# A change to a kernel

A Trainium2 kernel in Tile. Each change is traced through the code before it is run; then its result is given, and at the end why.

## The inputs

From the reference program:

~~~python
D_MODEL = 1024
BATCH = 1
SEQ = 256
DEPTH = 2
HEAD_DIM = 64
A_HEADS = 6
A_KV_HEADS = 2
B_HEADS = 6
C_HEADS = 4
C_KV_HEADS = 2
MIX_WIDTH = HEAD_DIM * (A_HEADS + B_HEADS + C_HEADS)
PROJ_WIDTHS = (A_HEADS * HEAD_DIM, A_KV_HEADS * HEAD_DIM, A_KV_HEADS * HEAD_DIM,
               B_HEADS * HEAD_DIM, B_HEADS * HEAD_DIM, B_HEADS * HEAD_DIM,
               C_HEADS * HEAD_DIM, C_KV_HEADS * HEAD_DIM, C_KV_HEADS * HEAD_DIM)
PROJ_WIDTH = sum(PROJ_WIDTHS)
ROPE_THETA = 10000.0
GRID_W = 64
Q_BLOCK = 128
DILATED_PATTERNS = ((128, 1), (512, 4), (2048, 16))
LOCAL_HALF_WINDOW = 128
LOCAL_BLOCK = 128
PEER_HEADS = 8
N_KEYS = 128
N_EXPERTS = N_KEYS * N_KEYS
PEER_TOPK = 16
PEER_DK = 128
PEER_CHUNK = 128
NORM_EPS = 1e-6
NEG_INF = -1e30
ATTN_SCALE = HEAD_DIM ** -0.5
kernel_name = "hybrid_parallel_heads_peer_encoder"
_drawn_inputs = setup_inputs
def setup_inputs(seed: int = 0) -> dict:
    key = jax.random.key(seed)
    ks = jax.random.split(key, 12)
    f32 = jnp.float32
    nrm = lambda k, shape: jax.random.normal(k, shape, dtype=f32)
    return {
        "x": nrm(ks[0], (BATCH, SEQ, D_MODEL)),
        "attn_norm": 1.0 + 0.02 * nrm(ks[1], (DEPTH, D_MODEL)),
        "w_in": nrm(ks[2], (DEPTH, D_MODEL, PROJ_WIDTH)) * D_MODEL ** -0.5,
        "qk_gain": 1.0 + 0.02 * nrm(ks[3], (DEPTH, 3, 2, HEAD_DIM)),
        "sink_logits": 0.5 * nrm(ks[4], (DEPTH, C_HEADS)),
        "out_norm": 1.0 + 0.02 * nrm(ks[5], (DEPTH, MIX_WIDTH)),
        "w_out": nrm(ks[6], (DEPTH, MIX_WIDTH, D_MODEL)) * MIX_WIDTH ** -0.5,
        "ffn_norm": 1.0 + 0.02 * nrm(ks[7], (DEPTH, D_MODEL)),
        "peer_wq": nrm(ks[8], (DEPTH, D_MODEL, PEER_HEADS * PEER_DK)) * D_MODEL ** -0.5,
        "peer_keys": nrm(ks[9], (DEPTH, PEER_HEADS, 2, N_KEYS, PEER_DK // 2)) * (PEER_DK // 2) ** -0.5,
        "peer_u": nrm(ks[10], (DEPTH, N_EXPERTS, D_MODEL)) * D_MODEL ** -0.5,
        "peer_v": nrm(ks[11], (DEPTH, N_EXPERTS, D_MODEL)) * PEER_HEADS ** -0.5,
    }
def setup_inputs(seed=0):
    import zlib
    import numpy as np
    out = dict(_drawn_inputs(seed))
    spreads = {}
    factors = {'sink_logits': 8.0}
    for name, (base, spread) in spreads.items():
        noise = np.random.default_rng([zlib.crc32(name.encode()), seed]).standard_normal(out[name].shape)
        drawn = base * np.exp(spread * noise) if base else spread * noise
        out[name] = __import__('jax').numpy.asarray(drawn.astype(out[name].dtype))
    for name, factor in factors.items():
        out[name] = (out[name] * factor).astype(out[name].dtype)
    return out
~~~

## The kernel

This version passes the check below. Parts that the changes do not touch are left out, as marked.

~~~python
import math
from contextlib import ExitStack
import concourse.bass as bass
import concourse.tile as tile
from concourse import mybir
from concourse._compat import with_exitstack
F32 = mybir.dt.float32
I32 = mybir.dt.int32
BF = mybir.dt.bfloat16
U32 = mybir.dt.uint32
AF = mybir.ActivationFunctionType
OP = mybir.AluOpType
# ... lines 13 to 22 stand in the diff
C_ID = 0
C_IO = 128
C_BB = 144
C_BC = 656
C_TAB = 1168
C_END = 1680
class Meter:
    def __init__(self, engine, base, column):
        self.engine, self.base, self.column, self.spent = engine, base, column, 0.0
    def __getattr__(self, name):
        f = getattr(self.engine, name)
        def issue(*args, **kw):
            n = 0
            for a in (*args, *kw.values()):
                shape = getattr(a, "shape", None)
                if shape is not None:
                    n = max(n, math.prod(shape[1:]))
            self.spent += self.base + self.column * n
            return f(*args, **kw)
# ... lines 42 to 50 stand in the diff
    cp = ctx.enter_context(tc.tile_pool(name="cp", bufs=1))
# ... lines 52 to 58 stand in the diff
    def slab(name):
        return wp.tile([128, 2048], F32, tag="w8", name=name)
    def bank(tag, name):
        return pa.tile([128, 512], F32, tag=tag, name=name)
# ... lines 63 to 85 stand in the diff
        for i in tiles:
            t = slab(f"{name}{l}_{i}")
            for z in range(parts):
                cs = slice(z * (2048 // parts), (z + 1) * (2048 // parts))
                nc.sync.dma_start(t[:, cs], src[l, i, :, cs])
            dst.setdefault(l, []).append(t)
    def w_kv(l, k, c0, n):
        if n == 256:
            return WKV[l][2].rearrange("p (k c) -> p k c", k=8)[:, k, :]
        i = (0 if c0 == 0 else 3) + k // 4
        return WKV[l][i].rearrange("p (k c) -> p k c", k=4)[:, k % 4, :]
    def w_qi(l, k, c):
        return WQI[l][2 * c + k // 4].rearrange("p (k c) -> p k c", k=4)[:, k % 4, :]
    def w_o(l, m, z):
# ... lines 100 to 126 stand in the diff
        h = sp.tile([128, n], F32, tag="rs_h", name=f"{name}_h")
        r = sp.tile([128, n], F32, tag=tag, name=f"{name}_r")
        dve.tensor_scalar(t, a.bitcast(I32), 1, None, OP.logical_shift_right)
        dve.tensor_scalar(h, a, -0.5, None, OP.mult)
        dve.tensor_scalar(t, t, -1.0, float(0x5F3759DF), OP.mult, OP.add)
        src = t.bitcast(F32)
        for _ in range(3):
            if n == 1:
                dve.scalar_tensor_tensor(out=w, in0=src, scalar=h[:, 0:1], in1=src, op0=OP.mult, op1=OP.mult)
            else:
                dve.tensor_tensor(out=w, in0=src, in1=src, op=OP.mult)
                dve.tensor_tensor(out=w, in0=w, in1=h, op=OP.mult)
            dve.scalar_tensor_tensor(out=r, in0=w, scalar=1.5, in1=src, op0=OP.add, op1=OP.mult)
            src = r
        return r
    def rms_of(src, name, tag="rs_r"):
        sq = big(f"{name}_sq")
        ss = sp.tile([128, 2], F32, tag="ss", name=f"{name}_ss")
# ... lines 145 to 159 stand in the diff
    def norm_h(l, b):
        h = big(f"hT{l}{b}")
        HT[l, b] = h.rearrange("p (k t) -> p k t", k=8)
        def ev(j0, m, p):
# ... lines 164 to 172 stand in the diff
        t2 = big(f"{name}_t2")
        a1 = t1[:, :nh * 64].rearrange("p (h d) -> p h d", d=64)
# ... lines 175 to 192 stand in the diff
                for z in range(2):
# ... lines 194 to 202 stand in the diff
    def proj_kv(l, b, pieces=KCH):
        if (l, b) not in KRAW:
# ... lines 205 to 255 stand in the diff
        if p < 6:
            return 1, [(2 * (p - 3) + s, 2 + 2 * (p - 3) + s) for s in range(2)]
        return 2, [(p - 6 + 2 * s, 8 + s) for s in range(2)]
    KTILE = [0, 0, 0, 1, 2, 3, 4, 4]
    H2, H2T = {}, {}
    GROUPS = ((0, 3), (3, 6), (6, 8))
# ... lines 262 to 272 stand in the diff
                pr = 2 * g + i
                for s in range(2):
                    pe.matmul(SC[g][s][:, i * 256:(i + 1) * 256], QT[s * 64:(s + 1) * 64, pr, :],
                                     KT[s * 64:(s + 1) * 64, KTILE[pr], :], start=True, stop=True)
        def softmax(g):
            P = PR[g] = big(f"P{l}{b}{g}").rearrange("p (j k) -> p j k", j=4)
            m = sp.tile([128, 4], F32, tag="am", name=f"m{l}{b}{g}")
            nm = sp.tile([128, 4], F32, tag="anm", name=f"nm{l}{b}{g}")
            ls = sp.tile([128, 4], F32, tag="als", name=f"l{l}{b}{g}")
            src = {}
            for i in range(2):
                kind, _ = pair_info(2 * g + i)
                for s in range(2):
                    j = 2 * i + s
                    sv = SC[g][s][:, i * 256:(i + 1) * 256]
# ... lines 288 to 298 left out
            dve.tensor_scalar(nm, m, -1.0, None, OP.mult)
            for j in range(4):
                nc.scalar.activation(P[:, j, :], src[j], AF.Exp, bias=nm[:, j:j + 1], scale=1.0,
                                     accum_out=ls[:, j:j + 1])
            es = None
            if g == 3:
                es = sp.tile([128, 4], F32, tag="aes", name=f"es{l}{b}")
                dve.tensor_tensor(out=es, in0=SK, in1=nm, op=OP.add)
                nc.scalar.activation(es, es, AF.Exp)
            SM[g] = ls, es
        def divide(g):
            P = PR[g]
            ls, es = SM[g]
# ... lines 312 to 326 stand in the diff
            hds = []
            for i in range(2):
                kind, hd = pair_info(2 * g + i)
                hds += [(h % 2, 3 * kind + h // 2, vh, 2 * i + s) for s, (h, vh) in enumerate(hd)]
            lo = [a for a in hds if a[0] == 0]
            hi = [a for a in hds if a[0] == 1]
            for pair in zip(lo, hi):
                for t in range(2):
                    for o, mt, vh, j in pair:
# ... lines 336 to 342 stand in the diff
                if a >= e:
                    continue
                src = mix[a // 4][:, a % 4:a % 4 + e - a, :]
                dve.tensor_tensor(out=mT[:, a:e, :], in0=src,
# ... lines 347 to 445 stand in the diff
        EF[l, b] = sp.tile([128, 128], F32, tag="ef", name=f"ef{l}{b}", bufs=1)
        GATE[l, b] = sp.tile([128, 8, 16], F32, tag="gate", name=f"gate{l}{b}")
# ... lines 448 to 487 stand in the diff
        pos = sp.tile([128, 2, 16], U32, tag="rpos", name=f"rpos{nm}")[:, :n]
        FX = {}
        for hh in range(n):
            yield from top16(*[(val[:, p, hh, :], idx[:, p, hh, :], sS[:, p, hh * 128:(hh + 1) * 128], scr[:, p, :])
                               for p in range(2)])
            FX[hh] = sp.tile([128, 2, 16, 16], BF, tag="fx", name=f"fx{nm}{hh}")
            for p in range(2):
                nc.scalar.activation(FX[hh][:, p], idx[:, p, hh, :].unsqueeze(2).to_broadcast([128, 16, 16]),
                                     AF.Copy, scale=128.0 if p == 0 else 1.0)
            c = sp.tile([128, 112], F32, tag="rc", name=f"rc{nm}{hh}")
            dve.tensor_tensor(out=c[:, :64].rearrange("p (a b) -> p a b", a=4),
                                    in0=val[:, 0, hh, 0:4].unsqueeze(2).to_broadcast([128, 4, 16]),
                                    in1=val[:, 1, hh, :].unsqueeze(1).to_broadcast([128, 4, 16]), op=OP.add)
# ... lines 501 to 507 stand in the diff
        aw = sp.tile([128, 2, 16], F32, tag="aw", name=f"aw{nm}")[:, :n]
        ab = sp.tile([128, 2, 2, 16], BF, tag="ab", name=f"ab{nm}")[:, :, :n]
# ... lines 510 to 551 stand in the diff
        t = ROW[l, b, s] = slab(f"uv{l}{b}{s}")
        nc.gpsimd.indirect_dma_start(out=t, out_offset=None, in_=uv_rows[l],
                                     in_offset=bass.IndirectOffsetOnAxis(ap=EI[l, b, s // 16][:, s % 16:s % 16 + 1], axis=0))
    def dots(l, b, s):
        t = ROW[l, b, s]
        nc.vector.scalar_tensor_tensor(out=t[:, :1024], in0=t[:, :1024], scalar=1.0, in1=H2[l, b], op0=OP.mult,
# ... lines 558 to 576 stand in the diff
            dve.tensor_tensor(out=xs, in0=xs, in1=ACC[l, b][z], op=OP.add)
            if l == L - 1:
                nc.sync.dma_start(out[b * 128:(b + 1) * 128, z * 512:(z + 1) * 512], xs)
# ... lines 580 to 607 stand in the diff
    nc.sync.dma_start(GA, gains[0])
# ... lines 609 to 697 stand in the diff
    p = np.arange(128)
    con = np.zeros((128, C_END), np.float32)
# ... lines 700 to 704 left out
    tab = np.zeros((128, 2, 4, 64), np.float32)
# ... lines 706 to 731 left out
def kernel(x, attn_norm, w_in, qk_gain, sink_logits, out_norm, w_out, ffn_norm, peer_wq, peer_keys,
# ... lines 733 to 736 left out
    A = [np.asarray(t) for t in (x, attn_norm, w_in, qk_gain, sink_logits, out_norm, w_out, ffn_norm,
                                 peer_wq, peer_keys, peer_u, peer_v)]
    x, attn_norm, w_in, qk_gain, sink_logits, out_norm, w_out, ffn_norm, peer_wq, peer_keys, peer_u, peer_v = A
    L = w_in.shape[0]
# ... lines 741 to 748 left out
    wkv = np.concatenate([ka, kb, kc, va, vb, vc], axis=2)
    wkv = np.concatenate([slabs(wkv[:, :, :512], 512, 4), slabs(wkv[:, :, 512:768], 256, 8),
                          slabs(wkv[:, :, 768:], 512, 4)], axis=1)
    wqi = slabs(np.concatenate([heads(qa, [0, 3, 1, 4, 2, 5]), qb, heads(qc, [0, 2, 1, 3])], axis=2), 512, 4)
    uv = [np.concatenate([peer_u[l], peer_v[l]], axis=1) for l in range(2)]
    keys = peer_keys.transpose(0, 2, 4, 1, 3).reshape(L, 128, 8, 128)
    gains = np.concatenate([attn_norm.reshape(L, 8, 128).transpose(0, 2, 1),
                            out_norm.reshape(L, 8, 128).transpose(0, 2, 1),
                            ffn_norm.reshape(L, 8, 128).transpose(0, 2, 1)], axis=2)
    e = np.arange(64)
    swA, sw1 = e ^ 16, e ^ 32
    g = qk_gain.reshape(L, 6, 64)
    gs = np.concatenate([g[:, 0:2][:, :, swA], g[:, 2:][:, :, sw1]], axis=1)
    qkg = np.concatenate([g, gs], axis=1).reshape(L, 768)
# ... lines 763 to 769 stand in the diff
    for name, a in arrays.items():
        a = np.ascontiguousarray(a)
        feeds[f"in_{name}_dram"] = a
        args.append(nc.dram_tensor(f"in_{name}_dram", a.shape, mybir.dt.from_np(a.dtype), kind="ExternalInput").ap())
    args.append(nc.dram_tensor("out_0_dram", (256, 1024), F32, kind="ExternalOutput").ap())
# ... lines 775 to 778 left out
~~~

## The check

Each version is built for the chip and then run in the instruction-level simulator with its race detector on. The run must end, and the outputs must be finite and agree with the reference within bounds. A version can fail by a data race, a semaphore race, a deadlock, NaN or inf, wrong values, a read of memory that it has not written, or a refusal by the build. The simulator fills memory that was never written with NaN and refuses most reads of bytes that still belong to an earlier tile. Tile gives a tile its slot at its first write; tiles of one tag take their slots in the order in which the code first writes them, while other ready work may be reordered; a deadlock over slots is found when the kernel is built.

## Change 1, to the kernel above

~~~diff
--- before.py
+++ after.py
@@ -13,10 +13,12 @@
 AX = mybir.AxisListType
 PSUM = bass.MemoryType.PSUM
 NEG = -3.0e38
-N8 = 15
-DVE_SHARE = 1.15
-PE_SHARE = 0.72
-N4 = 9
+N8 = 16
+N4 = 10
+NPS = 6
+DVE_SHARE = 1.0
+PE_SHARE = 0.75
+AHEAD = 11
 EPS = 1e-6
 NKV = 1280
 NK = 640
@@ -42,9 +44,9 @@
         return issue
 @with_exitstack
 def tile_trunk(ctx: ExitStack, tc: tile.TileContext, x, wkv, wq_in, w_out, wq, keys, uv0, uv1,
-               cons, qkg, sinks, gains, ffn_gain, out):
+               cons, qkg, sinks, gains, out):
     nc = tc.nc
-    dve = Meter(nc.vector, 0.09, 1 / 960)
+    dve = Meter(nc.vector, 0.15, 1 / 960)
     pe = Meter(nc.tensor, 0.0, 4 / 2400)
     L = wkv.shape[0]
     ctx.enter_context(tc.manual_schedule())
@@ -52,7 +54,7 @@
     wp = ctx.enter_context(tc.tile_pool(name="wp", bufs=N8))
     t4 = ctx.enter_context(tc.tile_pool(name="t4", bufs=N4))
     sp = ctx.enter_context(tc.tile_pool(name="sp", bufs=2))
-    pp = ctx.enter_context(tc.tile_pool(name="pp", bufs=4, space=PSUM))
+    pp = ctx.enter_context(tc.tile_pool(name="pp", bufs=NPS, space=PSUM))
     pa = ctx.enter_context(tc.tile_pool(name="pa", bufs=1, space=PSUM))
     def big(name):
         return t4.tile([128, 1024], F32, tag="t4", name=name)
@@ -63,23 +65,20 @@
     def ps(name):
         return pp.tile([128, 512], F32, tag="ps", name=name)
     X = cp.tile([128, 2, 1024], F32, name="X")
-    CON = cp.tile([128, C_END - C_BB], F32, name="CON")
+    CON = cp.tile([128, C_TAB - C_BB], F32, name="CON")
     CI = cp.tile([128, C_BB], F32, name="CI")
     ident = CI[:, C_ID:C_ID + 128]
     iota = CI[:, C_IO:C_IO + 16]
     biasB = CON[:, 0:512].rearrange("p (b k) -> p b k", b=2)
     biasC = CON[:, 512:1024].rearrange("p (b k) -> p b k", b=2)
-    tab = CON[:, 1024:1536].rearrange("p (b t d) -> p b t d", b=2, t=4)
     iox = cp.tile([128, 16, 16], BF, name="iox")
     ones = cp.tile([128, 1], F32, name="ones")
     dve.memset(ones, 1.0)
     KT = cp.tile([128, 5, 256], F32, name="KT")
     V = cp.tile([128, 2, NK], F32, name="V")
     KEYS = cp.tile([128, 8, 128], F32, name="KEYS")
-    FG = cp.tile([128, 1024], F32, name="FG")
     GA = cp.tile([128, 24], F32, name="GA")
     SK = cp.tile([128, 4], F32, name="SK")
-    RT = cp.tile([128, 2, 2, 6, 64], F32, name="RT")
     QT = cp.tile([128, 8, 128], F32, name="QT")
     WKV, WQI, WO, WQ = {}, {}, {}, {}
     def load(src, dst, l, name, tiles, parts=1):
@@ -100,27 +99,37 @@
         return WO[l][m // 2].rearrange("p (m c) -> p m c", m=2)[:, m % 2, z * 512:(z + 1) * 512]
     def w_q(l, k, h):
         return WQ[l][h // 2].rearrange("p (k c) -> p k c", k=8)[:, k, (h % 2) * 128:(h % 2) * 128 + 128]
-    QG = {}
+    QG, TAB, RT = {}, {}, {}
     def load_small(l):
         if l:
             nc.sync.dma_start(GA, gains[l])
         g = QG[l] = big(f"qkg{l}")
         nc.sync.dma_start(g[:, :768], qkg[l].partition_broadcast(128))
+        t = big(f"tab{l}")
+        nc.sync.dma_start(t[:, :512], cons[:, C_TAB:])
+        TAB[l] = t[:, :512].rearrange("p (b t d) -> p b t d", b=2, t=4)
     def load_late(l):
         nc.sync.dma_start(KEYS, keys[l])
         nc.sync.dma_start(SK, sinks[l].partition_broadcast(128))
-        nc.sync.dma_start(FG, ffn_gain[l].partition_broadcast(128))
     def rope_tables(l):
         gv = QG[l][:, :768].rearrange("p (w s d) -> p w s d", w=2, s=6)
         for b in range(2):
+            t = big(f"rt{l}{b}")
+            r = RT[l, b] = t[:, :768].rearrange("p (w s d) -> p w s d", w=2, s=6)
             for m in range(3):
                 for w in range(2):
                     t = 2 * (m > 0) + w
                     dve.tensor_tensor(
-                        out=RT[:, b, w, 2 * m:2 * m + 2, :], in0=gv[:, w, 2 * m:2 * m + 2, :],
-                        in1=tab[:, b, t:t + 1, :].to_broadcast([128, 2, 64]), op=OP.mult)
-                    dve.tensor_scalar(RT[:, b, w, 2 * m, :], RT[:, b, w, 2 * m, :],
-                                            0.125, None, OP.mult)
+                        out=r[:, w, 2 * m:2 * m + 2, :], in0=gv[:, w, 2 * m:2 * m + 2, :],
+                        in1=TAB[l][:, b, t:t + 1, :].to_broadcast([128, 2, 64]), op=OP.mult)
+                    dve.tensor_scalar(r[:, w, 2 * m, :], r[:, w, 2 * m, :], 0.125, None, OP.mult)
+    room = [NPS]
+    def take(n):
+        while room[0] < n:
+            yield 1
+        room[0] -= n
+    def give(n):
+        room[0] += n
     def rsqrt(a, n, name, tag="rs_r"):
         t = sp.tile([128, n], I32, tag="rs_i", name=f"{name}_i")
         w = sp.tile([128, n], F32, tag="rs_w", name=f"{name}_w")
@@ -145,15 +154,19 @@
         for z in range(2):
             nc.scalar.activation(sq[:, z * 512:(z + 1) * 512], src[:, z * 512:(z + 1) * 512], AF.Square,
                                  scale=1.0 / 32, accum_out=ss[:, z:z + 1])
+        yield 1
         dve.tensor_scalar(ss[:, 0:1], ss[:, 0:1], ss[:, 1:2], EPS, OP.add, OP.add)
         return rsqrt(ss[:, 0:1], 1, name, tag)
     def transposes(src, n, dst_evac, name):
         for j0 in range(0, n, 4):
             m = min(4, n - j0)
+            yield from take(1)
             p = ps(f"{name}_{j0}")
             for j in range(m):
                 pe.transpose(p[:, j * 128:(j + 1) * 128],
                                     src[:, (j0 + j) * 128:(j0 + j + 1) * 128], ident)
+            yield 2
+            give(1)
             dst_evac(j0, m, p[:, :m * 128].rearrange("p (j t) -> p j t", t=128))
     HT = {}
     RH = {}
@@ -164,9 +177,10 @@
             dve.tensor_tensor(out=HT[l, b][:, j0:j0 + m, :], in0=p,
                                     in1=GA[:, j0:j0 + m].unsqueeze(2).to_broadcast([128, m, 128]),
                                     op=OP.mult)
-        transposes(X[:, b, :], 8, ev, f"hTp{l}{b}")
-        RH[l, b] = rms_of(X[:, b, :], f"h{l}{b}", f"rh{b}")
-    def qk_rope(raw, h0, nh, groups, b, name):
+        yield from transposes(X[:, b, :], 8, ev, f"hTp{l}{b}")
+        RH[l, b] = yield from rms_of(X[:, b, :], f"h{l}{b}", f"rh{b}")
+        yield 0
+    def qk_rope(raw, h0, nh, groups, rt, name):
         cs = slice(h0 * 64, (h0 + nh) * 64)
         rawv = raw[:, cs].rearrange("p (h d) -> p h d", d=64)
         t1 = big(f"{name}_t1")
@@ -175,18 +189,18 @@
         a2 = t2[:, :nh * 64].rearrange("p (h d) -> p h d", d=64)
         nc.scalar.activation(t1[:, :nh * 64], raw[:, cs], AF.Square, scale=0.125)
         ss = sp.tile([128, nh], F32, tag="qss", name=f"{name}_ss")
-        yield
+        yield 1
         dve.tensor_reduce(out=ss, in_=a1, axis=AX.X, op=OP.add)
         dve.tensor_scalar(ss, ss, EPS, None, OP.add)
-        yield
+        yield 0
         r = rsqrt(ss, nh, f"{name}_r")
-        yield
+        yield 0
         dve.tensor_tensor(out=rawv, in0=rawv, in1=r.unsqueeze(2).to_broadcast([128, nh, 64]),
                                 op=OP.mult)
-        yield
+        yield 0
         for f, n, s in groups:
             dve.tensor_tensor(out=a1[:, f:f + n, :], in0=rawv[:, f:f + n, :],
-                                    in1=RT[:, b, 0, s:s + 1, :].to_broadcast([128, n, 64]), op=OP.mult)
+                                    in1=rt[:, 0, s:s + 1, :].to_broadcast([128, n, 64]), op=OP.mult)
             q = 2 if s < 2 else 1
             e = 32 // q
             for c in range(q):
@@ -194,9 +208,9 @@
                     o = c * 32 + z * e
                     i = c * 32 + (1 - z) * e
                     dve.tensor_tensor(out=a2[:, f:f + n, o:o + e], in0=rawv[:, f:f + n, i:i + e],
-                                            in1=RT[:, b, 1, s:s + 1, o:o + e].to_broadcast([128, n, e]),
+                                            in1=rt[:, 1, s:s + 1, o:o + e].to_broadcast([128, n, e]),
                                             op=OP.mult)
-            yield
+            yield 0
         dve.tensor_tensor(out=rawv, in0=a1, in1=a2, op=OP.add)
     KRAW = {}
     KCH = ((0, 512), (512, 256), (768, 512))
@@ -205,51 +219,59 @@
             KRAW[l, b] = big(f"kraw{l}{b}")
         raw = KRAW[l, b]
         for c0, n in pieces:
+            yield from take(1)
             p = ps(f"pkv{l}{b}{c0}")
             for k in range(8):
                 pe.matmul(p[:, :n], HT[l, b][:, k, :], w_kv(l, k, c0, n), start=(k == 0), stop=(k == 7))
                 if k % 2 == 1:
-                    yield
+                    yield int(k == 7)
             r = RH[l, b][:, 0:1]
+            give(1)
             if c0 == 0:
                 nc.scalar.activation(raw[:, :512], p, AF.Copy, scale=r)
-                yield
-                yield from qk_rope(raw, 0, 8, ((0, 2, 1), (2, 6, 3)), b, f"kr{l}{b}")
+                yield from qk_rope(raw, 0, 8, ((0, 2, 1), (2, 6, 3)), RT[l, b], f"kr{l}{b}")
             elif c0 == 512:
                 nc.scalar.activation(raw[:, 512:640], p[:, :128], AF.Copy, scale=r)
                 nc.scalar.activation(V[:, b, :128], p[:, 128:256], AF.Copy, scale=r)
-                yield
-                yield from qk_rope(raw, 8, 2, ((0, 2, 5),), b, f"ks{l}{b}")
+                yield from qk_rope(raw, 8, 2, ((0, 2, 5),), RT[l, b], f"ks{l}{b}")
             else:
                 nc.scalar.activation(V[:, b, 128:], p, AF.Copy, scale=r)
-            yield
+            yield 0
     def keys_t(l, b, j0, j1):
+        yield from take(1)
         p = ps(f"kT{l}{b}{j0}")[:, :(j1 - j0) * 128]
         for j in range(j0, j1):
             pe.transpose(p[:, (j - j0) * 128:(j - j0 + 1) * 128],
                                 KRAW[l, b][:, j * 128:(j + 1) * 128], ident)
+        yield 1
+        give(1)
         nc.scalar.activation(KT[:, j0:j1, b * 128:(b + 1) * 128], p.rearrange("p (j t) -> p j t", t=128), AF.Copy)
     QRAW = {}
     def proj_q(l, b):
         raw = QRAW[l, b] = big(f"qraw{l}{b}")
         for c in range(2):
+            yield from take(1)
             p = ps(f"pq{l}{b}{c}")
             for k in range(8):
                 pe.matmul(p, HT[l, b][:, k, :], w_qi(l, k, c),
                                  start=(k == 0), stop=(k == 7))
-                if k == 7:
-                    nc.scalar.activation(raw[:, c * 512:(c + 1) * 512], p, AF.Copy, scale=RH[l, b][:, 0:1])
-                yield
+                yield int(k == 7)
+            give(1)
+            nc.scalar.activation(raw[:, c * 512:(c + 1) * 512], p, AF.Copy, scale=RH[l, b][:, 0:1])
     def rope_q(l, b):
         raw = QRAW[l, b]
-        yield from qk_rope(raw, 0, 16, ((0, 6, 0), (6, 6, 2), (12, 4, 4)), b, f"qr{l}{b}")
-        yield
+        yield from qk_rope(raw, 0, 16, ((0, 6, 0), (6, 6, 2), (12, 4, 4)), RT[l, b], f"qr{l}{b}")
+        yield 0
     def queries_t(l, b):
         raw = QRAW[l, b]
-        def ev(j0, m, p):
-            nc.scalar.activation(QT[:, j0:j0 + m, :], p, AF.Copy)
-        transposes(raw, 8, ev, f"qT{l}{b}")
-        yield
+        for j0 in (0, 4):
+            yield from take(1)
+            p = ps(f"qT{l}{b}{j0}")
+            for j in range(4):
+                pe.transpose(p[:, j * 128:(j + 1) * 128], raw[:, (j0 + j) * 128:(j0 + j + 1) * 128], ident)
+            yield 1
+            give(1)
+            nc.scalar.activation(QT[:, j0:j0 + 4, :], p.rearrange("p (j t) -> p j t", t=128), AF.Copy)
     def pair_info(p):
         if p < 3:
             return 0, [(p + 3 * s, s) for s in range(2)]
@@ -262,11 +284,14 @@
     RF = {}
     def attn(l, b, filler=None):
         idle = filler is not None
+        if not idle:
+            yield from take(2)
         mix = [(bank(f"acc{z}", f"mix{l}{b}{z}") if idle else ps(f"mix{l}{b}{z}")).rearrange("p (m q) -> p m q", m=4)
                for z in range(2)]
         mT = big(f"mT{l}{b}").rearrange("p (m q) -> p m q", m=8)
         sq = big(f"msq{l}{b}").rearrange("p (m q) -> p m q", m=8)
-        SC, PR, PTT, SM = {}, {}, {}, {}
+        SC, PR, PTT, SM, RAW, RM = {}, {}, {}, {}, {}, {}
+        put = set()
         def scores(g):
             SC[g] = [ps(f"sc{l}{b}{g}{s}") for s in range(2)]
             for i in range(2):
@@ -312,15 +337,21 @@
             if es is not None:
                 dve.tensor_tensor(out=ls, in0=ls, in1=es, op=OP.add)
             dve.reciprocal(ls, ls)
-            dve.tensor_tensor(out=P, in0=P, in1=ls.unsqueeze(2).to_broadcast([128, 4, 256]),
-                                    op=OP.mult)
+            if idle:
+                dve.tensor_tensor(out=P, in0=P, in1=ls.unsqueeze(2).to_broadcast([128, 4, 256]), op=OP.mult)
+            else:
+                for j in range(4):
+                    nc.scalar.activation(P[:, j, :], P[:, j, :], AF.Copy, scale=ls[:, j:j + 1])
         def values(g):
             P = PR[g]
             PT = big(f"PT{l}{b}{g}").rearrange("p (t j q) -> p t j q", t=2, j=4)
             for t in range(2):
+                yield from take(1)
                 p = ps(f"pt{l}{b}{g}{t}")
                 for j in range(4):
                     pe.transpose(p[:, j * 128:(j + 1) * 128], P[:, j, t * 128:(t + 1) * 128], ident)
+                yield 1
+                give(1)
                 nc.scalar.activation(PT[:, t, :, :], p.rearrange("p (j q) -> p j q", j=4), AF.Copy)
             PTT[g] = PT
         def pv(g):
@@ -336,7 +367,6 @@
                         pe.matmul(mix[mt // 4][o * 64:o * 64 + 64, mt % 4, :], V[:, t, vh * 64:(vh + 1) * 64],
                                          PTT[g][:, t, j, :], start=(t == 0), stop=(t == 1),
                                          skip_group_check=True)
-        RM = {}
         def leave(g):
             m0, m1 = GROUPS[g]
             for a, e in ((m0, min(m1, 4)), (max(m0, 4), m1)):
@@ -347,99 +377,119 @@
                                         in1=GA[:, 8 + a:8 + e].unsqueeze(2).to_broadcast([128, e - a, 128]),
                                         op=OP.mult)
                 nc.scalar.activation(sq[:, a:e, :], src, AF.Square)
+        def norm_sum(g):
+            m0, m1 = GROUPS[g]
+            yield from take(1)
+            t = ps(f"mss{l}{b}{g}")
+            for m in range(m0, m1):
+                pe.matmul(t[:, 0:1], sq[:, m, :], ones, start=(m == m0), stop=(m == m1 - 1))
+            yield 2
+            give(1)
+            ss = sp.tile([128, 1], F32, tag="mss", name=f"mssb{l}{b}{g}")
+            dve.tensor_scalar(ss, t[:, 0:1], 1.0 / (128 * (m1 - m0)), EPS, OP.mult, OP.add)
+            RM[g] = rsqrt(ss, 1, f"mr{l}{b}{g}")
+            yield 0
+        def add(g, z, p):
+            xs = X[:, b, z * 512:(z + 1) * 512]
+            dve.scalar_tensor_tensor(out=xs, in0=p, scalar=RM[g][:, 0:1], in1=xs, op0=OP.mult, op1=OP.add)
+        def product(g, z):
+            m0, m1 = GROUPS[g]
+            p = ps(f"wo{l}{b}{g}{z}")
+            for m in range(m0, m1):
+                pe.matmul(p, mT[:, m, :], w_o(l, m, z), start=(m == m0), stop=(m == m1 - 1))
+            return p
         def project(g):
-            m0, m1 = GROUPS[g]
-            if idle and g == 0:
-                pw = pa.tile([128, 1024], F32, tag="hm", name=f"wo{l}{b}{g}")
-                pz = [pw[:, 0:512], pw[:, 512:1024]]
-            else:
-                pz = [ps(f"wo{l}{b}{g}{z}") for z in range(2)]
-            def norm():
-                t = ps(f"mss{l}{b}{g}")
-                for m in range(m0, m1):
-                    pe.matmul(t[:, 0:1], sq[:, m, :], ones, start=(m == m0), stop=(m == m1 - 1))
-                ss = sp.tile([128, 1], F32, tag="mss", name=f"mssb{l}{b}{g}")
-                dve.tensor_scalar(ss, t[:, 0:1], 1.0 / (128 * (m1 - m0)), EPS, OP.mult, OP.add)
-                return rsqrt(ss, 1, f"mr{l}{b}{g}")
-            if g == 2:
-                r = norm()
+            yield from norm_sum(g)
             for z in range(2):
-                for m in range(m0, m1):
-                    pe.matmul(pz[z], mT[:, m, :], w_o(l, m, z),
-                                     start=(m == m0), stop=(m == m1 - 1))
-                if g < 2 and z == 0:
-                    r = norm()
-                yield
+                yield from take(1)
+                p = product(g, z)
+                yield 2
+                give(1)
+                add(g, z, p)
+                yield 0
+        def front(g):
+            while g > 1 and g - 2 not in put:
+                yield 1
+            yield from take(2)
+            scores(g)
+            yield 2
+            give(2)
+            softmax(g)
+            yield 2
+            divide(g)
+            yield 1
+            yield from values(g)
+        def back():
+            for g in range(4):
+                while g not in PTT:
+                    yield 1
+                pv(g)
+                put.add(g)
+                yield 2
+                if g:
+                    leave(g - 1)
+                    if g == 3:
+                        give(2)
+                    yield 1
+                    yield from project(g - 1)
+        def chain_idle():
+            scores(0)
+            softmax(0)
+            scores(1)
+            softmax(1)
+            divide(0)
+            steps(filler, 4)
+            rest(keys_t(l, 1, 4, 5))
+            rest(filler)
+            rest(values(0))
+            scores(2)
+            divide(1)
+            softmax(2)
+            pv(0)
+            rest(values(1))
+            scores(3)
+            divide(2)
+            softmax(3)
+            pv(1)
+            rest(values(2))
+            leave(0)
+            divide(3)
+            p0 = [product(0, z) for z in range(2)]
+            rest(norm_sum(0))
             for z in range(2):
-                xs = X[:, b, z * 512:(z + 1) * 512]
-                dve.scalar_tensor_tensor(out=xs, in0=pz[z], scalar=r[:, 0:1], in1=xs,
-                                               op0=OP.mult, op1=OP.add)
-        def wait(n):
-            if idle:
-                steps(filler, n)
-        scores(0)
-        yield
-        softmax(0)
-        yield
-        scores(1)
-        yield
-        softmax(1)
-        yield
-        divide(0)
-        wait(4)
-        yield
+                add(0, z, p0[z])
+            pv(2)
+            rest(values(3))
+            leave(1)
+            p1 = [product(1, 0)]
+            rest(norm_sum(1))
+            pv(3)
+            leave(2)
+            p1.append(product(1, 1))
+            for z in range(2):
+                add(1, z, p1[z])
+            rest(norm_sum(2))
+            for z in range(2):
+                add(2, z, product(2, z))
         if idle:
-            keys_t(l, 1, 4, 5)
-        values(0)
-        scores(2)
-        yield
-        divide(1)
-        softmax(2)
-        yield
-        pv(0)
-        values(1)
-        scores(3)
-        yield
-        divide(2)
-        softmax(3)
-        yield
-        pv(1)
-        values(2)
-        yield
-        leave(0)
-        divide(3)
-        yield
-        yield from project(0)
-        pv(2)
-        values(3)
-        yield
-        leave(1)
-        yield
-        p1 = project(1)
-        next(p1)
-        yield
-        pv(3)
-        yield
-        leave(2)
-        yield
-        yield from p1
-        yield from project(2)
+            chain_idle()
+        else:
+            yield from side_by_side(*[front(g) for g in range(4)], back())
         h2t = big(f"h2T{l}{b}").rearrange("p (k t) -> p k t", k=8)
         H2T[l, b] = h2t
         def ev(j0, m, p):
             dve.tensor_tensor(out=h2t[:, j0:j0 + m, :], in0=p,
                                     in1=GA[:, 16 + j0:16 + j0 + m].unsqueeze(2).to_broadcast([128, m, 128]),
                                     op=OP.mult)
-        transposes(X[:, b, :], 8, ev, f"h2Tp{l}{b}")
-        yield
-        RF[l, b] = rms_of(X[:, b, :], f"f{l}{b}", f"rf{b}")
-        yield
+        yield from transposes(X[:, b, :], 8, ev, f"h2Tp{l}{b}")
+        RF[l, b] = yield from rms_of(X[:, b, :], f"f{l}{b}", f"rf{b}")
+        yield 0
     def mixer_in(l, b):
-        H2[l, b] = pa.tile([128, 1024], F32, tag="hm", name=f"h2p{l}{b}")
-        for z in range(2):
-            hs = slice(z * 512, (z + 1) * 512)
-            dve.scalar_tensor_tensor(out=H2[l, b][:, hs], in0=X[:, b, hs], scalar=RF[l, b][:, 0:1],
-                                           in1=FG[:, hs], op0=OP.mult, op1=OP.mult)
+        h2 = H2[l, b] = big(f"h2{l}{b}")
+        def ev(j0, m, p):
+            nc.scalar.activation(h2[:, j0 * 128:(j0 + m) * 128].rearrange("p (j t) -> p j t", t=128), p, AF.Copy,
+                                 scale=RF[l, b][:, 0:1])
+        yield from transposes(H2T[l, b].rearrange("p k t -> p (k t)"), 8, ev, f"h2p{l}{b}")
     BEST, EF, EI, DOT, DONE, GATE, ACT = {}, {}, {}, {}, {}, {}, {}
     def route_alloc(l, b):
         BEST[l, b] = sp.tile([128, 8, 16], F32, tag="best", name=f"best{l}{b}")
@@ -448,40 +498,44 @@
     def top16(*lists):
         for val, idx, src, scr in lists:
             dve.max(out=val[:, 0:8], in_=src)
-        yield
+        yield 0
         for val, idx, src, scr in lists:
             dve.match_replace(out=scr, in_to_replace=val[:, 0:8], in_values=src, imm_value=NEG)
-        yield
+        yield 0
         for val, idx, src, scr in lists:
             dve.max(out=val[:, 8:16], in_=scr)
-        yield
+        yield 0
         for val, idx, src, scr in lists:
             dve.max_index(out=idx[:, 0:8], in_max=val[:, 0:8], in_values=src)
-        yield
+        yield 0
         for val, idx, src, scr in lists:
             dve.max_index(out=idx[:, 8:16], in_max=val[:, 8:16], in_values=scr)
-        yield
+        yield 0
     def route(l, b, h0, n):
         nm = f"{l}{b}{h0}"
+        yield from take(1)
         pq = ps(f"rq{nm}")
         for hh in range(n):
             h = h0 + hh
             for k in range(8):
                 pe.matmul(pq[:, hh * 128:(hh + 1) * 128], w_q(l, k, h),
                                  H2T[l, b][:, k, :], start=(k == 0), stop=(k == 7))
-            yield
+            yield int(hh == n - 1)
         q2 = sp.tile([128, 256], F32, tag="q2", name=f"q2{nm}", bufs=1)
+        give(1)
         nc.scalar.activation(q2[:, :n * 128], pq[:, :n * 128], AF.Copy)
-        yield
+        yield from take(2)
         sS = sp.tile([128, 2, 256], F32, tag="sS", name=f"sS{nm}", bufs=1)
         pk = [ps(f"rs{nm}{p}") for p in range(2)]
         for hh in range(n):
             for p in range(2):
                 pe.matmul(pk[p][:, hh * 128:(hh + 1) * 128], q2[p * 64:(p + 1) * 64, hh * 128:(hh + 1) * 128],
                                  KEYS[p * 64:(p + 1) * 64, h0 + hh, :], start=True, stop=True)
+        yield 1
+        give(2)
         for p in range(2):
             nc.scalar.activation(sS[:, p, :n * 128], pk[p][:, :n * 128], AF.Copy, scale=RF[l, b][:, 0:1])
-        yield
+        yield 1
         val = sp.tile([128, 2, 2, 16], F32, tag="rval", name=f"rv{nm}")[:, :, :n]
         idx = sp.tile([128, 2, 2, 16], U32, tag="ridx", name=f"ri{nm}")[:, :, :n]
         scr = sp.tile([128, 2, 128], F32, tag="rscr", name=f"rscr{nm}", bufs=1)
@@ -501,7 +555,7 @@
             dve.tensor_tensor(out=c[:, 64:].rearrange("p (a b) -> p a b", a=12),
                                     in0=val[:, 0, hh, 4:16].unsqueeze(2).to_broadcast([128, 12, 4]),
                                     in1=val[:, 1, hh, 0:4].unsqueeze(1).to_broadcast([128, 12, 4]), op=OP.add)
-            yield
+            yield 0
             yield from top16((BEST[l, b][:, h0 + hh, :], pos[:, hh, :], c, scr[:, 0, :112]))
         ia = sp.tile([128, 2, 16], I32, tag="ia", name=f"ia{nm}")[:, :n]
         ib = sp.tile([128, 2, 16], I32, tag="ib", name=f"ib{nm}")[:, :n]
@@ -510,42 +564,42 @@
         dve.tensor_scalar(ia, pos.bitcast(I32), 4, None, OP.logical_shift_right)
         dve.tensor_scalar(ib, pos, 48.0, -48.0, OP.max, OP.add)
         dve.tensor_scalar(ib, ib, 2, None, OP.logical_shift_right)
-        yield
+        yield 0
         dve.tensor_tensor(out=aw, in0=ia, in1=ib, op=OP.max)
         dve.tensor_copy(ab[:, 0], aw)
         t1 = sp.tile([128, 2, 16], F32, tag="rt1", name=f"rt1{nm}")[:, :n]
         dve.tensor_scalar(t1, aw, 4.0, 48.0, OP.mult, OP.add)
         dve.scalar_tensor_tensor(out=t1, in0=aw, scalar=16.0, in1=t1, op0=OP.mult, op1=OP.min)
         dve.tensor_tensor(out=ab[:, 1], in0=pos, in1=t1, op=OP.subtract)
-        yield
+        yield 0
         cs = slice(16 * h0, 16 * (h0 + n))
         for hh in range(n):
             eq = sp.tile([128, 2, 16, 16], BF, tag="eq", name=f"eq{nm}{hh}", bufs=1)
             dve.tensor_tensor(out=eq, in0=ab[:, :, hh, :].unsqueeze(2).to_broadcast([128, 2, 16, 16]),
                                     in1=iox.unsqueeze(1).to_broadcast([128, 2, 16, 16]), op=OP.is_equal)
-            yield
+            yield 0
             dve.tensor_tensor(out=eq, in0=eq, in1=FX[hh], op=OP.mult)
-            yield
+            yield 0
             dve.tensor_reduce(out=EF[l, b][:, 16 * (h0 + hh):16 * (h0 + hh) + 16],
                                     in_=eq.rearrange("p w x k -> p k (w x)"), axis=AX.X, op=OP.add)
-            yield
+            yield 0
         ei = sp.tile([128, 32], I32, tag="ei", name=f"ei{nm}", bufs=6)
         dve.tensor_copy(ei[:, :16 * n], EF[l, b][:, cs])
         for hh in range(n):
             EI[l, b, h0 + hh] = ei[:, 16 * hh:16 * hh + 16]
         DONE.setdefault((l, b), set()).update(range(h0, h0 + n))
-        yield
+        yield 0
         g = GATE[l, b][:, h0:h0 + n, :]
         best = BEST[l, b][:, h0:h0 + n, :]
         s = sp.tile([128, 2], F32, tag="gs", name=f"gs{nm}")[:, :n]
         dve.tensor_tensor(out=g, in0=best, in1=best[:, :, 0:1].to_broadcast([128, n, 16]), op=OP.subtract)
         nc.scalar.activation(g, g, AF.Exp)
-        yield
+        yield 1
         dve.tensor_reduce(out=s, in_=g, axis=AX.X, op=OP.add)
         dve.reciprocal(s, s)
         dve.tensor_tensor(out=g, in0=g, in1=s.unsqueeze(2).to_broadcast([128, n, 16]), op=OP.mult)
         GATED.setdefault((l, b), set()).update(range(h0, h0 + n))
-        yield
+        yield 0
     GATED = {}
     ROW, ACC = {}, {}
     def fetch(l, b, s):
@@ -558,19 +612,15 @@
                                        op1=OP.mult, accum_out=DOT[l, b][:, s:s + 1])
     DG = {}
     def weigh(l, b, s):
-        a = ACT[l, b]
-        nc.scalar.activation(a[:, s:s + 2], DOT[l, b][:, s:s + 2], AF.Gelu)
-        gate = GATE[l, b].rearrange("p h k -> p (h k)")
-        for i in range(s, s + 2):
-            nc.scalar.activation(a[:, i:i + 1], a[:, i:i + 1], AF.Copy, scale=gate[:, i:i + 1])
-        for i in range(s, s + 2):
-            d = DG[l, b, i] = sp.tile([128, 128], F32, tag="dg", name=f"dg{l}{b}{i}", bufs=6)
-            nc.scalar.activation(d, ident, AF.Copy, scale=a[:, i:i + 1])
+        a = ACT[l, b][:, s:s + 1]
+        nc.scalar.activation(a, DOT[l, b][:, s:s + 1], AF.Gelu)
+        nc.scalar.activation(a, a, AF.Copy, scale=GATE[l, b].rearrange("p h k -> p (h k)")[:, s:s + 1])
+        d = DG[l, b, s] = sp.tile([128, 128], F32, tag="dg", name=f"dg{l}{b}{s}", bufs=4)
+        nc.scalar.activation(d, ident, AF.Copy, scale=a)
     def gather_up(l, b, s):
-        for i in range(s, s + 2):
-            for h in range(2):
-                nc.tensor.matmul(ACC[l, b][h], DG[l, b, i], ROW[l, b, i][:, 1024 + h * 512:1536 + h * 512],
-                                 start=(i == 0), stop=(i == 127), skip_group_check=True)
+        for h in range(2):
+            nc.tensor.matmul(ACC[l, b][h], DG[l, b, s], ROW[l, b, s][:, 1024 + h * 512:1536 + h * 512],
+                             start=(s == 0), stop=(s == 127), skip_group_check=True)
     def settle(l, b):
         for z in range(2):
             xs = X[:, b, z * 512:(z + 1) * 512]
@@ -580,28 +630,51 @@
     def open_block(l, b):
         DOT[l, b] = sp.tile([128, 128], F32, tag="dot", name=f"dot{l}{b}")
         ACT[l, b] = sp.tile([128, 128], F32, tag="act", name=f"act{l}{b}")
-        mixer_in(l, b)
     uv_rows = (uv0, uv1)
-    def run(*gens):
-        gens = list(gens)
-        while gens:
-            for g in list(gens):
-                if next(g, 0) == 0:
-                    gens.remove(g)
     def chain(*gens):
         for g in gens:
-            for _ in g:
-                yield 1
+            yield from g
     def once(f, *a):
         f(*a)
-        yield 1
+        yield 0
     def steps(gen, n):
         for _ in range(n):
-            if next(gen, 0) == 0:
+            if next(gen, None) is None:
                 return
     def rest(gen):
         for _ in gen:
             pass
+    def side_by_side(*gens):
+        due = {g: 0 for g in gens}
+        now = 0
+        while due:
+            for g in list(due):
+                while due.get(g, now + 1) <= now:
+                    n = next(g, None)
+                    if n is None:
+                        del due[g]
+                    else:
+                        due[g] = now + n
+                        if n == 0:
+                            yield 0
+            if due and min(due.values()) > now:
+                now += 1
+                yield 1
+    class Lane:
+        def __init__(self, *gens):
+            self.gen, self.due, self.left = chain(*gens), 0, True
+        def step(self, now=None):
+            if not self.left or (now is not None and self.due > now):
+                return False
+            n = next(self.gen, None)
+            self.left = n is not None
+            if now is not None:
+                self.due = now + (n or 0)
+            return True
+    def finish(*lanes, until=None):
+        while any(x.left for x in lanes) and not (until and until()):
+            for x in lanes:
+                x.step()
     HEADS = ((0, 1), (1, 1), (2, 2), (4, 2), (6, 2))
     nc.sync.dma_start(X[:, 0, :], x[0:128, :])
     nc.sync.dma_start(CI, cons[:, :C_BB])
@@ -609,89 +682,86 @@
     load(wkv, WKV, 0, "wkv", (0, 1), 2)
     nc.sync.dma_start(X[:, 1, :], x[128:256, :])
     load(wkv, WKV, 0, "wkv", (2,))
-    nc.sync.dma_start(CON[:, 1024:], cons[:, C_TAB:])
     load_small(0)
     load(wkv, WKV, 0, "wkv", (3, 4))
     load(wq_in, WQI, 0, "wqi", range(4))
-    nc.sync.dma_start(CON[:, :1024], cons[:, C_BB:C_TAB])
+    nc.sync.dma_start(CON, cons[:, C_BB:C_TAB])
     load_late(0)
     dve.tensor_copy(iox, iota.unsqueeze(2).to_broadcast([128, 16, 16]))
-    norm_h(0, 0)
+    rest(norm_h(0, 0))
     kv = proj_kv(0, 0)
     steps(kv, 4)
-    norm_h(0, 1)
+    rest(norm_h(0, 1))
     rope_tables(0)
     rest(kv)
     rest(proj_q(0, 0))
     rest(rope_q(0, 0))
-    keys_t(0, 0, 0, 4)
-    keys_t(0, 0, 4, 5)
+    rest(keys_t(0, 0, 0, 4))
+    rest(keys_t(0, 0, 4, 5))
     for l in range(L):
         if l:
-            norm_h(l, 1)
+            rest(norm_h(l, 1))
         load(w_out, WO, l, "wo", range(4))
         rest(proj_kv(l, 1, KCH[:2]))
         if l == 0:
             rest(queries_t(0, 0))
-        keys_t(l, 1, 0, 4)
+        rest(keys_t(l, 1, 0, 4))
         values1 = proj_kv(l, 1, KCH[2:])
-        at = attn(l, 0, values1)
-        steps(at, 5)
-        rest(values1)
+        rest(attn(l, 0, values1))
         load(wq, WQ, l, "wq", range(4))
-        rest(at)
         open_block(l, 0)
         route_alloc(l, 0)
+        rq = Lane(*[route(l, 0, *h) for h in HEADS])
+        def routed(h, b):
+            return len(GATED.get((l, b), ())) >= min(h + 1, 8)
+        hm = mixer_in(l, 0)
         pq1 = proj_q(l, 1)
-        rq = chain(*[route(l, 0, *h) for h in HEADS])
-        def routed(h, b):
-            while len(GATED.get((l, b), ())) < min(h + 1, 8):
-                steps(rq, 1)
         while 0 not in DONE.get((l, 0), ()):
-            steps(rq, 1)
+            rq.step()
+            steps(hm, 1)
             steps(pq1, 1)
-        bg = chain(pq1, rope_q(l, 1), queries_t(l, 1), attn(l, 1))
+        rest(hm)
         fetch(l, 0, 0)
         rest(pq1)
-        routed(1, 0)
+        finish(rq, until=lambda: routed(1, 0))
+        bg = Lane(rope_q(l, 1), queries_t(l, 1), attn(l, 1), mixer_in(l, 1))
+        now = 0
         for b in range(2):
             ACC[l, b] = [bank(f"acc{z}", f"acc{l}{b}{z}") for z in range(2)]
             d0, p0 = dve.spent, pe.spent
             for s in range(128):
-                routed(min(s // 16 + 1, 7) if s % 16 else s // 16, b)
+                now += 1
+                while dve.spent - d0 < DVE_SHARE * (s + 1) and pe.spent - p0 < PE_SHARE * (s + 1):
+                    first, then = (bg, rq) if routed(min((s + AHEAD) // 16 + 1, 7), b) else (rq, bg)
+                    if not (first.step(now) or then.step(now)):
+                        break
+                while not routed(min(s // 16 + 1, 7) if s % 16 else s // 16, b):
+                    if not rq.step():
+                        bg.step()
+                if b == 0 and s == 100:
+                    finish(bg, rq)
+                    route_alloc(l, 1)
+                    rq = Lane(*[route(l, 1, *h) for h in HEADS])
+                if b == 0 and s == 114:
+                    finish(rq, until=lambda: routed(0, 1))
+                    open_block(l, 1)
+                if b == 1 and s == 16 and l + 1 < L:
+                    load_small(l + 1)
+                    load(wkv, WKV, l + 1, "wkv", range(5))
+                    rope_tables(l + 1)
+                    bg = Lane(norm_h(l + 1, 0), proj_kv(l + 1, 0), keys_t(l + 1, 0, 0, 4), keys_t(l + 1, 0, 4, 5),
+                              once(load, wq_in, WQI, l + 1, "wqi", range(4)), once(load_late, l + 1),
+                              proj_q(l + 1, 0), rope_q(l + 1, 0), queries_t(l + 1, 0))
+                if b == 1 and s == 72:
+                    finish(rq, bg, until=lambda: not rq.left)
                 if b or s:
                     fetch(l, b, s)
                 dots(l, b, s)
                 if b == 1 and s == 1:
                     settle(l, 0)
-                turn = 0
-                while dve.spent - d0 < DVE_SHARE * (s + 1) and pe.spent - p0 < PE_SHARE * (s + 1):
-                    gens = (rq, bg) if turn % 2 == 0 else (bg, rq)
-                    if next(gens[0], 0) == 0 and next(gens[1], 0) == 0:
-                        break
-                    turn += 1
-                if s % 2:
-                    weigh(l, b, s - 1)
-                    if s > 1:
-                        gather_up(l, b, s - 3)
-                if b == 0 and s == 100:
-                    rest(bg)
-                    rest(rq)
-                    route_alloc(l, 1)
-                    rq = chain(*[route(l, 1, *h) for h in HEADS])
-                if b == 1 and s == 16 and l + 1 < L:
-                    load_small(l + 1)
-                    load(wkv, WKV, l + 1, "wkv", range(5))
-                    rope_tables(l + 1)
-                    bg = chain(once(norm_h, l + 1, 0), proj_kv(l + 1, 0), once(keys_t, l + 1, 0, 0, 4),
-                               once(keys_t, l + 1, 0, 4, 5), once(load, wq_in, WQI, l + 1, "wqi", range(4)),
-                               once(load_late, l + 1), proj_q(l + 1, 0), rope_q(l + 1, 0), queries_t(l + 1, 0))
-                if b == 1 and s == 72:
-                    rest(rq)
-            gather_up(l, b, 126)
-            if b == 0:
-                open_block(l, 1)
-        rest(bg)
+                weigh(l, b, s)
+                gather_up(l, b, s)
+        finish(bg)
         settle(l, 1)
 def _constants():
     import numpy as np
@@ -763,7 +833,7 @@
     arrays = {
         "x": x.reshape(256, 1024), "wkv": wkv, "wqi": wqi, "w_out": slabs(w_out, 1024, 2),
         "wq": slabs(peer_wq, 256, 8), "keys": keys, "uv0": uv[0], "uv1": uv[1], "cons": _constants(), "qkg": qkg, "sinks": sink_logits[:, [0, 2, 1, 3]],
-        "gains": gains, "ffn_gain": ffn_norm,
+        "gains": gains,
     }
     nc = _bacc.Bacc("TRN2", target_bir_lowering=False, num_devices=1, dynamic_dma_scratch_size=4096)
     feeds, args = {}, []
~~~

### Trace

1. The diff in order:
   - Constants: `wp` has 16 slots, `t4` 10, `pp` 6.
   - `CON` loses the rope table. `FG`, `RT` and the `ffn_gain` argument go. `TAB` and `RT[l, b]` become `t4` tiles.
   - A ledger `room`/`take`/`give` counts `ps` banks, and generators yield a delay.
   - `attn` splits into `chain_idle` and `front`/`back`.
   - `mixer_in` builds H2 in SBUF by transposing H2T back.
   - `weigh` and `gather_up` handle one `s`, with `dg` at 4 slots.
   - `Lane`, `finish` and `side_by_side` drive the emission, and the main loop is reordered.

2. PSUM. `pp` takes 6 banks, and `acc0` and `acc1` one each. The old `hm` tag (1024 fp32, two banks) has no user left. The sum is 8 of 8.

3. SBUF per partition. Growth is one slab (8192) and one `t4` (4096). Removed are 2048 of `CON`, 4096 of `FG`, 6144 of `RT` and 1024 of `dg`. The net is 12288 - 13312 = -1024 bytes, less than the version that builds.

4. Do the new tiles get their bytes? `TAB` reads `cons[:, C_TAB:]`, 1680 - 1168 = 512 columns, equal to 2·4·64. `r` is 768 columns = 2·6·64, and its view is bound before the inner `t = 2 * (m > 0) + w` rebinds `t`. `steps(kv, 4)` stops at the yield of k = 7, so `RT[l, b]` is looked up only after `rope_tables(0)`. `arrays` drops `ffn_gain` at the same position as the signature does, with `out` last.

5. H2 values. Before: X · RF · FG. Now H2T holds X transposed times `GA[:, 16:24]`, which the host fills from `ffn_norm`. Transposing back and scaling by `RF[l, b][:, 0:1]` gives the same product, all 1024 columns in two chunks. `RF` carries a token per partition, the right axis after the second transpose. The operands are fp32, ScalarE reads PSUM, and `dots` now reads two SBUF tensors starting at partition 0. Values hold.

6. `t4` slots, limit 10. First ropes: HT00, HT01, RT00, RT01, KRAW, QRAW, t1, t2 = 8. Background `attn`: H2T0, H2_0, mT, sq, two P, two PT = 8, because `front` waits on `put` for g - 2. Block 1 with next layer: H2T1, H2_1, RT0, RT1, HT, KRAW, t1, t2 = 8. QKG and TAB end at `rope_tables`. No cycle.

7. `wp` slots, limit 16. At the next-layer prefetch: WQ 4, WKV 5, WQI 4 = 13, leaving 3 for rows, each released by its own `gather_up`. During block 0: WO 4 and WQ 4 leave 8 once `rest(pq1)` ends WQI. Progress remains.

8. Does the ledger match the emission? Each `give` is followed by its evacuation with no yield between, for example `give(2)` then `softmax(g)`. The first holders in the background `attn` are mix 2, then `front` 2 each. With fronts 0 and 1 both holding, room is 6 - 2 - 4 = 0. `while not routed(...): if not rq.step(): bg.step()` would spin if `rq` sat in `take` just then, since `step` returns True. Is that met? `AHEAD = 11` puts `rq` first from s = 5 for heads 2 and 3 and from s = 37 for heads 4 and 5. The forced need comes at s = 17 and s = 49. The timed loop lets `bg` advance while `rq` waits, so the take stage should be past 12 trips later. Unlikely, though not excluded by counting alone.

9. Do any bare `yield`s remain, which `next(g, None) is None` would read as an end? `norm_h`, `qk_rope`, `top16`, `route`, `project` and `once` all yield ints. None is seen.

10. Buffers shared across lanes. `load_late(l + 1)` rewrites KEYS from `bg` during block 1, and `route(l, 1, 6, 2)` must be emitted before it. Estimating meters: a single head costs about 10, a pair about 16, so `rq` needs about 50 before the last pair's key matmuls. Block 0's work before s = 100 is about 85 against a budget of 101, so about 15 carries over. Then 27 trips and 17 trips give about 60 by s = 16. `bg` needs about 19 more of DVE before `load_late`. The order holds by estimate, with moderate margin. GA is rewritten at s = 16, after `finish(bg, rq)` at s = 100 closed its last readers. X[:, 0] is settled at s = 1, before `norm_h(l + 1, 0)`.

11. ACC handover. The old code gathered first at s = 3, after `settle(l, 0)` at s = 1. Now `gather_up(l, 1, 0)` runs at s = 0 and writes `acc0`, a one-slot tag whose earlier tile is still read by `settle(l, 0)` at s = 1. Does that cycle? The matmul waits for DVE's settle. Before settle, DVE has `dots(l, 1, 0)`, the s = 1 steps and `dots(l, 1, 1)`. `dots` needs H2_1 and rows only, and rows have free slots. A route step that emits the last head's matmuls or the key matmuls yields 1, and its DVE reader comes two or three trips later, beyond s = 1. Only the forced loop, with head 1 unrouted, would put a DVE reader of a later PE matmul ahead of settle; step 10 places `rq` past head 1. PE therefore waits, settle runs, PE goes on. A build that insisted on one global order would refuse it, but `manual_schedule` keeps the written order only per engine, so DVE can reach settle while PE waits.

12. Small rings. `ei` has 6 slots: block 1's fourth tile reuses heads 2 and 3 of block 0 (last row s = 63), and the fifth reuses heads 4 and 5 (s = 95), both before s = 100. `dg` at 4 has one writer and one reader pair per trip. `dot` and `act` have two slots for two blocks. They close.

13. `start=(s == 0)` and `stop=(s == 127)` still bracket one accumulation per bank. `chain_idle` holds at most two products and a norm bank, within 6.

14. Weighing. The riskiest access is the first write of `ACC[l, 1]` ahead of `settle(l, 0)`, closed by settle needing nothing that sits behind the waiting matmul. Next is the KEYS reload order. No certain fault was found. The forecast is a pass, with deadlock as the main alternative.

Verdict before the run: it passes the check (chance of passing: 64 in 100).

### Result

The version passed the check. It also gave the right result on a Trainium2 chip.

## Why change 1 passed

A near version read memory that it had not written, or went out of bounds:

~~~text
RuntimeError: Attempt to read data for sbuf tensor V_82 (id: 12) accessed memory that's uninitialized
~~~

From that version to this one:

~~~diff
--- before.py
+++ after.py
@@ -17,6 +17,7 @@
 N4 = 10
 NPS = 6
-DVE_SHARE = 1.15
-PE_SHARE = 0.70
+DVE_SHARE = 1.0
+PE_SHARE = 0.75
+AHEAD = 11
 EPS = 1e-6
 NKV = 1280
@@ -440,4 +441,5 @@
             steps(filler, 4)
             rest(keys_t(l, 1, 4, 5))
+            rest(filler)
             rest(values(0))
             scores(2)
@@ -730,8 +732,11 @@
             for s in range(128):
                 now += 1
-                while (dve.spent - d0 < DVE_SHARE * (s + 1) and pe.spent - p0 < PE_SHARE * (s + 1)
-                       and (bg.step(now) or rq.step(now))):
-                    pass
-                finish(rq, bg, until=lambda: routed(min(s // 16 + 1, 7) if s % 16 else s // 16, b))
+                while dve.spent - d0 < DVE_SHARE * (s + 1) and pe.spent - p0 < PE_SHARE * (s + 1):
+                    first, then = (bg, rq) if routed(min((s + AHEAD) // 16 + 1, 7), b) else (rq, bg)
+                    if not (first.step(now) or then.step(now)):
+                        break
+                while not routed(min(s // 16 + 1, 7) if s % 16 else s // 16, b):
+                    if not rq.step():
+                        bg.step()
                 if b == 0 and s == 100:
                     finish(bg, rq)
~~~

The place most easily broken is the block-1 half of V. `values1 = proj_kv(l, 1, KCH[2:])` is handed to `attn` as `filler`. No `take` blocks in it, since `chain_idle` holds nothing in `room`, so `steps(filler, 4)` consumes the yields at k = 1, 3, 5, 7 and stops before `give(1)` and `nc.scalar.activation(V[:, b, 128:], p, AF.Copy, scale=r)`. `rest(filler)` emits that write.

`pv(0)` covers pairs 0 and 1, with vh 0 and 1, columns 0:128, already written by the 512 piece. `pv(1)` covers pairs 2 and 3. Pair 3 has vh 2 and 3, so at t = 1 it reads `V[:, 1, 128:256]`. The write must be emitted before it, and it is.

The near version lacks `rest(filler)`. Its generator is never resumed, so those columns are never written, and its message is an uninitialised read of sbuf tensor `V_82`. The message names no instruction; in layer 0, `pv(1)` is the likely first reader. The old kernel was protected by `rest(values1)` after `steps(at, 5)`. The deciding rule, that a generator emits nothing past its last resumed yield, comes from the code; the refusal of unwritten bytes comes from the message and the stated check.

The trace in hindsight. One clause proves false, without harm: step 8 says that each `give` is followed by its evacuation, but in `back` the `give(2)` for the mix banks comes after `leave(g - 1)`, their last reader. The pass was reached without the deciding check: no step follows `filler` to its V write. Step 4 counted the same four yields for `steps(kv, 4)` but did not apply the count to `steps(filler, 4)`. Step 13 counts only the product and norm banks of `chain_idle` and leaves out the scores, filler, keys and values banks. Step 8 rests on an estimate of how far `rq` gets, step 10 on estimated meter totals, and step 11 partly on how the builder treats order. The pass settles, for this build, the possible spin in `take`, the KEYS reload order, and the `acc0` write emitted ahead of `settle(l, 0)`.

To carry over. When a change alters the yields of a generator that is advanced by a fixed count, count the yields up to its last write and find the line that runs the rest before the first reader.
